# A change to a kernel

A Trainium2 kernel in raw Bass. Each change is traced through the code before it is run; then its result is given, and at the end why.

## The inputs

From the reference program:

~~~python
D_MODEL = 1024
BATCH = 1
SEQ = 1024
DEPTH = 1
DEC_BATCH = 8
DEC_SEQ = 8
PAST_LEN = 1024
PAGE_SIZE = 128
D_CONV = D_MODEL // 2
CONV_WIDTH = 3
N_HEADS = 8
HEAD_DIM = 64
D_ATT = N_HEADS * HEAD_DIM
D_FF = 4 * D_MODEL
Q_BLOCK = 128
RMS_EPS = 1e-6
SB_BIAS_INIT = -8.0
SPLIT_POINTS = (D_CONV, 2 * D_CONV, 3 * D_CONV,
                3 * D_CONV + D_ATT, 3 * D_CONV + 2 * D_ATT, 3 * D_CONV + 3 * D_ATT,
                3 * D_CONV + 3 * D_ATT + D_MODEL)
D_IN = 3 * D_CONV + 3 * D_ATT + 2 * D_MODEL
kernel_name = "hybrid_shortconv_stickbreaking_step"
_drawn_inputs = setup_inputs
def setup_inputs(seed: int = 0) -> dict:
    key = jax.random.key(seed)
    ks = jax.random.split(key, 20)
    n_pages = PAST_LEN // PAGE_SIZE
    n_used = DEC_BATCH * n_pages
    n_pool = n_used + n_used // 4
    f32 = jnp.float32
    x_prompt = jax.random.normal(ks[0], (BATCH, SEQ, D_MODEL), f32)
    x_sample = jax.random.normal(ks[1], (DEC_BATCH, DEC_SEQ, D_MODEL), f32)
    cache_k = jax.random.normal(ks[2], (DEPTH, n_pool, PAGE_SIZE, N_HEADS, HEAD_DIM), f32)
    cache_v = jax.random.normal(ks[3], (DEPTH, n_pool, PAGE_SIZE, N_HEADS, HEAD_DIM), f32)
    state_conv = jax.random.normal(ks[4], (DEPTH, DEC_BATCH, CONV_WIDTH - 1, D_CONV), f32)
    page_table = jax.random.permutation(ks[5], n_pool)[:n_used].astype(jnp.int32).reshape(DEC_BATCH, n_pages)
    norm1_w = 1.0 + 0.02 * jax.random.normal(ks[6], (DEPTH, D_MODEL), f32)
    w_in = jax.random.normal(ks[7], (DEPTH, D_MODEL, D_IN), f32) * D_MODEL ** -0.5
    conv_w = jax.random.normal(ks[8], (DEPTH, CONV_WIDTH, D_CONV), f32) * CONV_WIDTH ** -0.5
    w_proj_conv = jax.random.normal(ks[9], (DEPTH, D_CONV, D_MODEL), f32) * D_CONV ** -0.5
    w_proj_attn = jax.random.normal(ks[10], (DEPTH, D_ATT, D_MODEL), f32) * D_ATT ** -0.5
    att_bias = SB_BIAS_INIT + 0.1 * jax.random.normal(ks[16], (DEPTH, N_HEADS), f32)
    w_out = jax.random.normal(ks[11], (DEPTH, D_MODEL, D_MODEL), f32) * D_MODEL ** -0.5
    norm2_w = 1.0 + 0.02 * jax.random.normal(ks[12], (DEPTH, D_MODEL), f32)
    w_up = jax.random.normal(ks[13], (DEPTH, D_MODEL, D_FF), f32) * D_MODEL ** -0.5
    w_down = jax.random.normal(ks[14], (DEPTH, D_FF, D_MODEL), f32) * D_FF ** -0.5
    norm_f_w = 1.0 + 0.02 * jax.random.normal(ks[15], (D_MODEL,), f32)
    return {"x_prompt": x_prompt, "x_sample": x_sample, "cache_k": cache_k, "cache_v": cache_v,
            "state_conv": state_conv, "page_table": page_table, "norm1_w": norm1_w, "w_in": w_in,
            "conv_w": conv_w, "w_proj_conv": w_proj_conv, "w_proj_attn": w_proj_attn,
            "att_bias": att_bias, "w_out": w_out,
            "norm2_w": norm2_w, "w_up": w_up, "w_down": w_down, "norm_f_w": norm_f_w}
def setup_inputs(seed=0):
    import zlib
    import numpy as np
    out = dict(_drawn_inputs(seed))
    spreads = {}
    factors = {'cache_k': 5.94,
     'cache_v': 4.694,
     'w_proj_attn': 4.687,
     'att_bias': 8.0,
     'norm2_w': 3.39,
     'norm_f_w': 2.846}
    for name, (base, spread) in spreads.items():
        noise = np.random.default_rng([zlib.crc32(name.encode()), seed]).standard_normal(out[name].shape)
        drawn = base * np.exp(spread * noise) if base else spread * noise
        out[name] = __import__('jax').numpy.asarray(drawn.astype(out[name].dtype))
    for name, factor in factors.items():
        out[name] = (out[name] * factor).astype(out[name].dtype)
    return out
~~~

## The kernel

This version passes the check below. Parts that the changes do not touch are left out, as marked.

~~~python
from contextlib import ExitStack
import collections
import itertools
import concourse.bass as bass
from concourse import mybir
F32 = mybir.dt.float32
F32R = mybir.dt.float32r
I32 = mybir.dt.int32
ALU = mybir.AluOpType
ACT = mybir.ActivationFunctionType
P = 128
EPS = 1e-6
Z_MAX = 40.0
MASKED = -1e30
Q, K, V, C, U, B = range(6)
GRAN = 4
# ... lines 17 to 23 stand in the diff
                 w_proj_conv, w_proj_attn, att_bias, w_out, norm2_w, w_up, w_down, norm_f_w,
                 y_prompt, y_sample, k_prompt, v_prompt, conv_prompt, k_sample, v_sample, conv_sample):
    _, SEQ, D = x_prompt.shape
    NSEQ, NEW, _ = x_sample.shape
    _, N_POOL, PAGE, NH, HD = cache_k.shape
    N_PAGES = page_table.shape[1]
    DC = state_conv.shape[3]
    D_FF = w_up.shape[2]
    SMP = NSEQ * NEW
    NTOK = SEQ + SMP
    KT = D // P
    NB = SEQ // P
    NPAIR = NH * HD // P
    PAST = N_PAGES * PAGE
    KEYS = PAST + SMP
    NQ = D_FF // D
    NITER = NSEQ // 2
    assert PAGE == P and 2 * HD == P and DC == NPAIR * P and NB == 8 and PAST == 8 * P and 2 * NEW * NSEQ == P
    CH = [(0, 364), (364, 728), (728, NTOK)]
    COL = {Q: 3 * DC, K: 3 * DC + D // 2, V: 3 * DC + D, C: DC, U: 2 * DC, B: 0}
# ... lines 44 to 50 left out
    kv_out = {K: (k_prompt.rearrange("o b a p h d -> p (o b a) (h d)"), k_sample.rearrange("o b t h d -> (o b t) (h d)")),
# ... lines 52 to 59 left out
    with ctx:
# ... lines 61 to 78 left out
        AT_CW = NPAIR * N_OLD
        AT_W2 = AT_CW + 3 * NPAIR
        N_COL = AT_W2 + KT
        cols = place("cols", [P, N_COL - AT_CW], F32)
        w2c = cols[:, AT_W2 - AT_CW:AT_W2 - AT_CW + KT]
# ... lines 84 to 90 left out
        WIDE = KT * NTOK
# ... lines 92 to 95 left out
        HW = SEQ + 2 * SMP
        r1l = r1 + 4 * KT * HW
        assert KT * (HW + SEQ) == 2 * WIDE
        mh, ml = place("mh", [P, KT * HW], F32R, r1), place("ml", [P, KT * SEQ], F32R, r1l)
        hh, hl = place("hh", [P, KT * HW], F32R, r1), place("hl", [P, KT * SEQ], F32R, r1l)
        r3 = cursor[0]
        br = place("br", [P, WIDE], F32)
# ... lines 103 to 105 left out
        qd = [place(f"qd{h}", [P, SEQ], F32R, r3 + (2 + h) * 4 * NTOK) for h in range(2)]
# ... lines 107 to 116 left out
        xn += [place(f"xn{1 + s}", [P, D], F32, r1l + (4 + s) * 4 * SEQ) for s in range(3)]
# ... lines 118 to 138 left out
        NV = 2 + SEQ + NSEQ * (2 + NEW)
        NZ, NT = 4, 2
        kx = [place("kx0", [P, NTOK], F32R)]
        vcu = place("vcu", [P, NV], F32)
        vhl = place("vhl", [P, NB * 2 * P], F32R)
        zc = [place(f"zc{s}", [P, SEQ], F32) for s in range(NZ)]
        sp = [place(f"sp{s}", [P, SEQ], F32) for s in range(2)]
# ... lines 146 to 152 left out
        qz = [place(f"qz{h}", [P, SEQ], F32R) for h in range(2)]
# ... lines 154 to 156 left out
        TILE = 4 * NEW
# ... lines 158 to 186 left out
        def sem(name, credit=0):
            s = ctx.enter_context(nc.semaphore(name))
            if credit:
                credits.append((s, credit))
            return s
# ... lines 192 to 206 left out
        evac_hi = sem("evac_hi")
        turn_full = sem("turn_full")
        turned_used = sem("turned_used")
        th_made, tl_made = sem("th_made"), sem("tl_made")
        z_full = sem("z_full")
        zc_ready = sem("zc_ready")
        exp_done, sp_made, suffix_made, arg_made, w_made = (sem(n) for n in ("exp_done", "sp_made", "suffix_made", "arg_made", "w_made"))
        stage_made = sem("stage_made")
        stage_out = [sem(f"stage_out{s}", 1) for s in range(2)]
        vh_made, v_made = sem("vh_made"), sem("v_made")
        otmp_made, o_made = sem("otmp_made"), sem("o_made")
# ... lines 218 to 223 stand in the diff
        qblk_zero, qblk_made = sem("qblk_zero"), sem("qblk_made")
        s_turned = sem("s_turned")
        kct_act, kct_dve = sem("kct_act"), sem("kct_dve")
        logits_done, sums_done = sem("logits_done"), sem("sums_done")
        new_z_read, s_zc = sem("new_z_read"), sem("s_zc")
        s_exp, s_sp, s_suffix, s_arg, s_w = (sem(n) for n in ("s_exp", "s_sp", "s_suffix", "s_arg", "s_w"))
        swt_made = sem("swt_made")
        so_full, so_copied, so_made = sem("so_full"), sem("so_copied"), sem("so_made")
        gate_done, gate_free = sem("gate_done"), sem("gate_free")
        gate_out = [sem(f"gate_out{s}") for s in range(2)]
        gate_in = [sem(f"gate_in{s}") for s in range(KT)]
# ... lines 235 to 249 left out
        UNITS = 2 * NB
        UNIT = [(h, t) for top in range(NB - 1, 0, -2) for h in range(2) for t in (top, top - 1)]
        def width(u):
            return (UNIT[u][1] + 1) * P
        def groups(u):
            n = width(u) // P
            return [(a, min(a + GRAN, n)) for a in range(0, n, GRAN)]
        def has(u):
            return 0 <= u < UNITS
        def is_pair_end(u):
            return has(u) and u % 2 == 1
        order = []
        pending, pending_from = [], [0]
        def turns_of(n):
# ... lines 264 to 272 stand in the diff
                order.append(("logits", i, n + 1))
            if n <= 1:
                if n >= 0:
                    order.append(("v_copy", i, n + 1))
                if n >= 0:
                    order.append(("suffix", i, n))
                order.append(("cap", i, n + 1))
                if n >= 0:
                    order.append(("weights", i, n))
                order.append(("softplus", i, n + 1))
            else:
                if has(n) and n > 2:
                    order.append(("softplus", i, n))
                for what in turns_of(n):
                    if what == "suffix" and has(n - 1) and n > 2:
                        order.append(("suffix", i, n - 1))
                    elif what == "low" and has(n - 3):
# ... lines 290 to 302 stand in the diff
                order.extend(("av", i, n - 3, j) for j in range(len(groups(n - 3))))
            if has(n - 2):
                order.extend(("turn", i, n - 2, j) for j in range(len(groups(n - 2))))
        FIRST, LAST = 2, UNITS + 3
        TAIL = UNITS - 4
        N_SHORT = 4
        N_LATE = 8
        AHEAD = 0.95
        def work(n):
            return 4 * P + sum(width(u) for u in (n + 1, n - 1, n - 2, n - 3) if has(u))
        def nothing():
            pass
        def head_pair(i):
            dense = iter([(k, c) for k in range(6) for c in range(3)])
            late = []
            upto = TAIL - 1
# ... lines 319 to 321 left out
            def dense_halves(n):
                seen = sum(work(m) for m in range(FIRST, n + 1))
                while n >= FIRST and len(late) < 2 * N_LATE and seen * 2 * N_LATE >= (len(late) + 1) * total * AHEAD:
# ... lines 325 to 328 left out
                    if late[-1][0] == "first_half" and chunk == (B, 0):
                        pending.extend(("conv", i, w) for w in range(3))
                        pending.extend(("b_out", i, c) for c in range(3))
                        pending_from[0] = n
            if i == 0:
# ... lines 334 to 345 left out
                half_of(Q, 0, 0)
                half_of(Q, 0, 1)
                turn_block(3)
                turn_block(4)
                half_of(K, 0, 0)
                turn_block(5)
                root(6)
                half_of(K, 0, 1)
                root(7)
                half_of(Q, 1, 0)
                turn_block(6)
                root(8)
                half_of(Q, 1, 1)
                turn_block(7)
                half_of(K, 1, 0)
                turn_block(8)
                half_of(K, 1, 1)
                for k, c in ((Q, 2), (K, 2)):
# ... lines 364 to 368 left out
            else:
# ... lines 370 to 378 left out
                for n in range(TAIL, LAST + 1):
                    unit_slot(i - 1, n, next_half if n < TAIL + N_SHORT else next_halves)
# ... lines 381 to 403 left out
        for n in range(TAIL, LAST + 1):
            unit_slot(NPAIR - 1, n, gate_half_step if n < TAIL + N_SHORT else gate_chunk)
        order.append(("p1_end",))
        order.extend(("load", "k", 0, g) for g in range(GRAN))
        N_BESIDE = 2 * (LAST + 1 - TAIL) - N_SHORT
# ... lines 409 to 443 left out
        for k, after in enumerate((0, 1, 1, 2, 2, 3, 3, 4)):
# ... lines 445 to 449 left out
        for h in range(N_BESIDE, N_GATE):
            order.append(next(gate_half))
            order.extend(beside.pop(h, ()))
# ... lines 453 to 459 left out
        HIGH = [e for e in DENSE if e[1] in (Q, K)]
        high_no = {e: n for n, e in enumerate(HIGH)}
        FIRST_BANK = {Q: (0, 0, 2), K: (1, 1, 1)}
        AFTER = {(Q, 1): (Q, 0), (K, 1): (K, 0), (K, 2): (K, 1), (V, 0): (Q, 1), (V, 1): (K, 2), (V, 2): (Q, 2)}
        def dense_bank(i, k, c):
            return FIRST_BANK[k][c] if i == 0 and k in (Q, K) else c
# ... lines 466 to 476 left out
        def chunk_read(eng, i, k, c):
            if k in (V, C):
                eng.wait_ge(dense_copied, i * 6 + 3 * (k - V) + c + 1)
            else:
                eng.wait_ge(dense_free, free_no[i, k, c] + 1 + 3)
        def bank_free(eng, i, k, c):
            if i == 0 and (k, c) in AFTER:
                chunk_read(eng, 0, *AFTER[k, c])
            elif i == 0 and k in (Q, K):
                pass
            elif k == Q:
                eng.wait_ge(dense_free, i * 12 + c + 1)
            else:
                chunk_read(eng, i, k - 1, c)
        def by_dve(t):
            return t % 2 == 1
        def kct_copied(eng, j, t):
            if by_dve(t):
                eng.wait_ge(kct_dve, j * (2 * GRAN) + (t + 1) // 2)
            else:
                eng.wait_ge(kct_act, j * (2 * GRAN) + t // 2 + 1)
        def kct_free(eng, j, t):
            group = j * GRAN + t // GRAN
            if group >= 2:
                eng.wait_ge(logits_done, group - 1)
        def key_use(j):
# ... lines 503 to 508 stand in the diff
            return i % 2 * NTOK
        def b_source(k):
            at = (k + 2) % NPAIR if k < NPAIR else k
            return slice(at * NTOK, at * NTOK + (NTOK if k < NPAIR else SEQ))
        def b_sample(tile):
            return blocks(tile, NTOK)[:, NPAIR:KT, SEQ:NTOK]
        T3 = [(0, 3 * P), (3 * P, 6 * P), (6 * P, NTOK)]
        PASSES = {-1: [((6, 7, 8), (0, 1)), ((0, 1, 2), (0, 1)), ((3, 4, 5), (0, 1))],
                  NQ - 1: [((0, 1, 2), (0, 1))]}
        for g in range(NQ - 1):
            PASSES[g] = [(tuple(range(6)), (0,)), (tuple(range(6)), (1,)), ((6, 7, 8), (0, 1))]
        LAST_BLOCKS = (3, 4, 5, 8, 6, 7)
        FINAL = (0, 1, 2) + LAST_BLOCKS
        def deep(g, p):
            return 3 - len(PASSES[g][p][1])
# ... lines 524 to 544 left out
        for g in range(NQ):
            tail += [(what, g, j, c) for j in range(2 if g == 0 else 0, KT) for c in range(3) for what in ("up", "relu")]
            for p in range(len(PASSES[g])):
                tail += [("rows", g, p, q) for q in range(KT // deep(g, p))]
# ... lines 549 to 561 left out
        for e in tail:
# ... lines 563 to 572 left out
            elif e[0] == "rows":
# ... lines 574 to 577 left out
                if q == KT // deep(g, p) - 1:
# ... lines 579 to 608 left out
        def _(sp_):
# ... lines 610 to 615 left out
            def halves(w, k0, col):
                return [w[:, k0 + 4 * s:k0 + 4 * s + 4, ds(col, P)] for s in range(2)]
# ... lines 618 to 623 left out
            def store_rows(i, tile, j):
# ... lines 625 to 628 left out
                if j < 2:
                    sp_.dma_start(prompt[:, j * GRAN:(j + 1) * GRAN, ds(i * P, P)], blocks(stage[s])).then_inc(stage_out[s], 16)
                else:
                    sp_.dma_start(sample[:, ds(i * P, P)], stage[s][0:SMP, 0:P]).then_inc(stage_out[s], 16)
            def in_tile(n):
# ... lines 634 to 639 left out
                else:
                    f = n - 6 * NPAIR - 2 * KT
                    weight_tile(n % 2, [wpc[:, 0:4, ds(f * P, P)], wpa[:, 0:4, ds(f * P, P)]], n + 1)
            def page_group(j, g, src, use):
                numbers = [sp_.value_load(pages[0:1, ds(j * (2 * N_PAGES) + g * GRAN + n, 1)]) for n in range(GRAN)]
                for n, page in enumerate(numbers):
                    sp_.dma_start(cache[g][:, n * NPAIR * P:(n + 1) * NPAIR * P].rearrange("p (o n) -> p o n", o=1),
                                  src[ds(page, 1), :, :].rearrange("o p n -> p o n")).then_inc(page_in[g], 16)
# ... lines 648 to 664 left out
            in_tile(Q)
            load_x(3)
            in_tile(K)
# ... lines 668 to 677 left out
            for e in order:
                if e[0] in ("dense", "first_half") and e[3] == 0:
                    in_tile(e[1] * 6 + e[2] + 2)
                elif e[0] == "k_out":
                    store_rows(e[1], K, e[2])
                    if e[2] == 1 and 0 < e[1] <= 2:
                        chunk_read(sp_, e[1] - 1, B, 2)
                        apart(sp_)
                        sp_.dma_start(convs[e[1] - 1], br[:, home(e[1] - 1):home(e[1] - 1) + NTOK]).then_inc(conv_out, 16)
# ... lines 687 to 694 left out
                elif e[0] == "p1_end":
                    with nc.allow_non_contiguous_dma(reason="small constants"):
                        for n in range(P // NEW):
                            sp_.dma_start(bias_s[n * NEW:(n + 1) * NEW, :],
                                          att_bias[:, n // 4 * 2 + n % 2:n // 4 * 2 + n % 2 + 1].to_broadcast([NEW, 1])).then_inc(bias_in, 16)
# ... lines 700 to 702 left out
                    for i in range(2):
                        sp_.dma_start(br[:, b_source(i)], convs[i]).then_inc(conv_in, 16)
                elif e[0] == "gates_back":
                    gates_back(e[1])
                elif e[0] == "load":
                    _, what, j, g = e
                    if what == "k":
# ... lines 710 to 725 left out
            def tail_views(tile):
# ... lines 727 to 730 left out
                if deep(g, p) == 1:
                    return [w[:, row + q, ds(512 * s, 512)] for s in range(2)]
                return [w[:, row + 2 * q + s, ds(512 * PASSES[g][p][1][0], 512)] for s in range(2)]
# ... lines 734 to 765 left out
        def _(pool):
# ... lines 767 to 789 left out
            def split_lo(s, t, behind=None):
                pool.wait_ge(w_hi, t + 1)
                if behind is not None:
                    pool.wait_ge(arg_made, behind[0] * UNITS + behind[1] + 1)
# ... lines 794 to 798 left out
            def cap_of(n):
                return ones[:, n * NEW:(n + 1) * NEW]
            for m in range(P // NEW):
                n = m // 2 % 2
                cap = cap_of(n) if m in (0, 2) else cap_of(2)
                step(g.memset(cap, 0.0))
                step(g.affine_select(out=cap, in_=cap, compare_op=ALU.is_gt, fill=1.0, base=-NEW * m,
                                     pattern=[[-1, NEW]], channel_multiplier=1))
                step(g.affine_select(out=cap, in_=cap, compare_op=ALU.is_ge, fill=1.0, base=NEW - 1 + NEW * m,
                                     pattern=[[0, NEW]], channel_multiplier=-1))
                if m not in (0, 2):
                    step(g.tensor_tensor(cap_of(n), cap_of(n), cap, ALU.mult))
            step(g.tensor_scalar(ones[:, 0:2 * NEW], ones[:, 0:2 * NEW], MASKED, Z_MAX, ALU.mult, ALU.add))
            step(g.memset(new_cap[:, :], MASKED))
            for j in range(NITER):
                for n in range(2):
                    at = j * SMP + (2 * j + n) * NEW
                    step(g.tensor_copy(new_cap[:, at:at + NEW], cap_of(n)))
            step(g.memset(ones[:, :], 1.0))
# ... lines 818 to 824 stand in the diff
            for n in range(4, 6 * NPAIR):
                split(n // 2, n % 2, (dense_done, 3 * (n - 2) + 3))
                split_lo(n % 2, n, unit_before(n))
            T0 = 3 * NPAIR
            def in_tile(n, used):
                split(n // 2, n % 2, used)
                split_lo(n % 2, n, unit_before(n) if n < 2 * T0 + 2 else None)
            G0 = 2 * T0
            for t in range(2 * KT):
                in_tile(G0 + t, (dense_done, P1_DENSE - 3 + 3 * t) if t < 2 else (gate_done, 3 * (t - 1)))
            for f in range(KT):
                in_tile(G0 + 2 * KT + f, (gate_done, 6 * KT - 3 + 3 * f) if f < 2 else (proj_done, 3 * (f - 1)))
            for n in range(len(TILES)):
# ... lines 838 to 843 left out
                high, low = by_hand(n)
# ... lines 845 to 847 left out
                g.tensor_copy(high[:, :], raw[n % 3][:, :]).then_inc(w_hi, 1)
                pool.wait_ge(w_hi, 2 * T1 + n + 1)
                apart(pool)
                g.tensor_tensor(low[:, :], raw[n % 3][:, :], f32(high[:, :]), ALU.subtract).then_inc(w_split, 1)
        @block.tensor
        def _(pe):
            mm, tr = nc.tensor.matmul, nc.tensor.transpose
            def product(out, w, lo_w, ks, mov_h, mov_l, cols, first=True, last=True):
                n = len(ks)
                for a, k in enumerate(ks):
                    x = slice(k * NTOK + cols[0], k * NTOK + cols[1])
# ... lines 859 to 875 left out
            def first_product():
                out, w = bank(dense_bank(0, Q, 0), 0, width_of(0)), CH[0]
# ... lines 878 to 911 left out
            for e in order:
# ... lines 913 to 935 left out
                elif e[0] == "gate":
# ... lines 937 to 939 left out
                    if half == 0:
                        pe.wait_ge(w_split, 6 * NPAIR + t + 1 + 2)
                        if d < 2:
                            chunk_read(pe, NPAIR - 1, B, d)
# ... lines 944 to 948 left out
                elif e[0] == "first_half":
                    _, i, k, c = e
                    if (i, k, c) == (0, Q, 0):
# ... lines 952 to 955 left out
                    if i == 0 and k == Q:
                        pe.wait_ge(xl_done, -(-CH[c][1] // P))
                    if i == 0 and (k, c) == (Q, 2):
# ... lines 959 to 964 left out
                elif e[0] == "k_out":
                    tb = turn_bank(e) * 512
                    chunk_read(pe, e[1], K, 2)
# ... lines 968 to 973 left out
                elif e[0] == "v_out":
                    tb = turn_bank(e) * 512
                    chunk_read(pe, e[1], V, 1 if e[2] == 0 else 2)
                    for b in range(GRAN * e[2], min(GRAN * e[2] + GRAN, NB + 1)):
                        n = P if b < NB else SMP
                        ins = tr(ps[0:n, tb + (b % GRAN) * P:tb + (b % GRAN) * P + P], vcu[:, b * P:b * P + n], ident[:, :])
                    ins.then_inc(turn_full, 1)
                elif e[0] == "logits":
# ... lines 982 to 985 left out
                    if u == 0:
                        chunk_read(pe, i, K, 2)
# ... lines 988 to 1114 left out
            def by_rows(g, b, h, k, w, lo_w, parts="high low"):
                t = step_no[g, b, h]
                if k == 0 and "high" in parts:
# ... lines 1118 to 1122 left out
                        pe.wait_ge(gated_a, 3 * KT - 1 + (t >= 4))
                high, low = (mh, ml) if g < 0 else (hh, hl)
                out, last = step_bank(t), k == KT - 1
                hi = high[:, k * HW + b * P:k * HW + b * P + P]
                if "high" in parts:
                    mm(out, hi, w, start=k == 0, stop=False)
                    if b < NB:
                        mm(out, low[:, k * SEQ + b * P:k * SEQ + b * P + P], w, start=False, stop=False)
                if "low" in parts:
                    return mm(out, hi, lo_w, start=False, stop=last)
            for e in tail:
# ... lines 1134 to 1140 stand in the diff
                    if g < 0:
                        if p == 0:
                            pe.wait_ge(m_lo, 3 * q + 3)
                        elif q == 0:
                            pe.wait_ge(m_lo, 3 * KT)
                    elif q == 0:
                        pe.wait_ge(h_lo, h_no[g, KT - 1, PASSES[g][p][0][-1] // 3] + 1)
# ... lines 1148 to 1160 stand in the diff
                elif e[0] == "block":
                    _, b, h = e
                    if (b, h) == (LAST_BLOCKS[0], 0):
                        pe.wait_ge(h_lo, len(h_no))
                    for k in range(KT):
                        high, low = by_hand(tile_no["rows", NQ - 1, 0, k])
                        ins = by_rows(NQ - 1, b, h, k, high[:, h * 512:h * 512 + 512], low[:, h * 512:h * 512 + 512])
                    ins.then_inc(step_done, 1)
                elif e[0] == "turn_y":
                    b = e[1]
                    n = rows_in(b)
# ... lines 1172 to 1193 left out
        def _(act):
# ... lines 1195 to 1197 left out
            def root(b):
# ... lines 1199 to 1206 left out
                A(r[0:n, 1:2], r[0:n, 0:1], ACT.Sqrt, scale=1.0 / D, bias=eps[0:n, 0:1]).then_inc(x_root, 1)
            def v_copy(i, c):
                a, z = CH[c]
                act.wait_ge(dense_done, dense_no[i, V, c] + 1)
                A(vcu[:, a:z], bank(c, 0, z - a), ACT.Copy).then_inc(dense_copied, 1)
            def evac(i, k, c):
                a, z = CH[c]
                src = bank(dense_bank(i, k, c), 0, (min(z, SEQ) if k == Q else z) - a)
                if k == Q:
                    z = min(z, SEQ)
                if k == V and c:
                    return
                if k in (Q, K):
                    act.wait_ge(dense_done, dense_no[i, k, c] + 1)
                    if k == Q and i:
                        act.wait_ge(z_full, i * UNITS)
                    for h in range(2):
                        r = slice(h * HD, h * HD + HD)
                        if k == K:
                            ins = A(kx[h][r, a:z], src[r], ACT.Copy)
                        else:
                            for to in range(2):
                                ins = A(qd[h][to * HD:to * HD + HD, a:z], src[r], ACT.Copy, scale=HD ** -0.5)
# ... lines 1230 to 1233 left out
                elif k == C:
# ... lines 1235 to 1238 left out
                    A(br[:, ds(home(i) + a, z - a)], src, ACT.Copy).then_inc(dense_copied, 1)
            def gate_evac(d):
# ... lines 1241 to 1244 left out
                A(gst[t % 2][:, a:z], bank(d % 2, 0, z - a), ACT.Copy).then_inc(gate_free, 1)
# ... lines 1246 to 1250 left out
            for e in order:
# ... lines 1252 to 1255 left out
                elif e[0] == "x_block":
# ... lines 1257 to 1259 left out
                    A(blocks(xh, NTOK)[:, :, b * P:b * P + n], blocks(ps[:, at:at + D])[:, :, 0:n], ACT.Copy).then_inc(xh_done, 1)
                elif e[0] == "x_root":
                    root(e[1])
                elif e[0] == "x_end":
                    act.wait_ge(cols_turned, 1)
                    A(ends[:, 0:AT_CW], bank(ZB, 0, AT_CW), ACT.Copy).then_inc(cols_made, 1)
                    A(cols[:, :], bank(ZB, AT_CW, N_COL), ACT.Copy).then_inc(cols_made, 1)
# ... lines 1267 to 1276 left out
                elif e[0] in ("k_out", "v_out"):
# ... lines 1278 to 1285 left out
                    tb = (TURN + turn_no[e] % 2) * 512
                    A(stage[s][0:n, 0:w], ps[0:n, tb:tb + w], ACT.Copy).then_inc(stage_made, 1)
                elif e[0] == "v_copy":
                    v_copy(e[1], e[2])
                elif e[0] == "softplus":
                    _, i, u = e
                    act.wait_ge(zc_ready, i * UNITS + u + 1)
                    A(sp[u % 2][:, 0:width(u)], zc[u % NZ][:, 0:width(u)], ACT.Exp).then_inc(exp_done, 1)
                    act.wait_ge(exp_done, i * UNITS + u + 1)
                    A(sp[u % 2][:, 0:width(u)], sp[u % 2][:, 0:width(u)], ACT.Ln, bias=1.0).then_inc(sp_made, 1)
                elif e[0] == "weights":
# ... lines 1297 to 1302 stand in the diff
                    n = both_turned((i, u), j)
                    x = UNIT[u][1] % 2 * P
                    act.wait_ge(turn_full, turn_no[e] + 1)
                    if u % 2 == 0 and n >= NT:
                        act.wait_ge(turned_used, n - NT + 1)
                    A(blocks(th[n % NT], 2 * P)[:, 0:z - a, x:x + P], blocks(bank(TURN + turn_no[e] % 2, 0, (z - a) * P)),
                      ACT.Copy).then_inc(th_made, 1)
                elif e[0] == "out":
                    _, i, u = e
                    h = UNIT[u][0]
                    act.wait_ge(turned_used, av_no[("av", i, u, len(groups(u)) - 1)] + 1)
# ... lines 1314 to 1316 left out
                    A(otmp[r, :], ps[o, AVB * 512:AVB * 512 + 2 * P], ACT.Copy).then_inc(otmp_made, 1)
                elif e[0] == "p1_end":
                    p1_over(act)
                    act.wait_ge(ends_turned, 1)
                    A(end_rows[:, :], ps[0:NPAIR * N_END, 2 * 512:2 * 512 + P], ACT.Copy).then_inc(end_rows_made, 1)
# ... lines 1322 to 1326 left out
                elif e[0] == "page":
                    _, j, t = e
                    if not by_dve(t):
                        kct_free(act, j, t)
                        act.wait_ge(s_turned, s_no[e] + 1)
                        A(blocks(kct[t // GRAN % 2][:, :], 512)[:, :, t % GRAN * P:(t % GRAN + 1) * P],
                          blocks(bank(TURN + s_no[e] % 2)), ACT.Copy).then_inc(kct_act, 1)
                elif e[0] == "b_split":
# ... lines 1335 to 1340 left out
                    A(bh[:, x], br[:, b_source(k)], ACT.Copy).then_inc(b_hi, 1)
                elif e[0] == "b_split_sample":
                    act.wait_ge(so_made, 2 * NITER)
                    A(b_sample(bh), b_sample(br), ACT.Copy).then_inc(b_hi, 1)
# ... lines 1345 to 1356 left out
                elif e[0] == "s_turn_w":
# ... lines 1358 to 1361 left out
                    A(swT[0:n, t * 512:t * 512 + w], ps[0:n, tb:tb + w], ACT.Copy).then_inc(swt_made, 1)
                elif e[0] == "s_new_sum":
                    _, j, n = e
                    act.wait_ge(so_full, j * 2 + n + 1)
                    A(so[n][:, :], ps[:, SUM[n] * 512:SUM[n] * 512 + P], ACT.Copy).then_inc(so_copied, 1)
            gate_evac(6 * KT - 1)
            for f in range(KT):
                for c in range(3):
# ... lines 1370 to 1373 left out
                    A(mh[:, f * HW + a:f * HW + z], gb[2 * f % KT][:, a:z], ACT.Copy).then_inc(m_hi, 1)
            act.preload_act_table_set("sqrt_and_others")
            squares = 0
            for e in tail:
                if e[0] == "norm":
# ... lines 1379 to 1382 left out
                    if b == NB:
                        A(x[0:SMP, :], x1[SMP:P, b * D:(b + 1) * D], ACT.Copy).then_inc(low_moved, 1)
# ... lines 1385 to 1387 left out
                    A(r[0:n, 1:2], r[0:n, 0:1], ACT.Sqrt, scale=1.0 / D, bias=eps[0:n, 0:1]).then_inc(n_root, 1)
                    act.wait_ge(n_rec, place_of[b] + 1)
                    A(x[0:n, :], own, ACT.Copy, scale=r[0:n, 2:3]).then_inc(n_scaled, 1)
                elif e[0] == "turn_y":
# ... lines 1392 to 1395 left out
                    for f in range(KT):
                        ins = A(yh[:, f * NTOK + b * P:f * NTOK + b * P + n], ps[:, at + f * P:at + f * P + n], ACT.Copy,
                                scale=w2c[:, f:f + 1])
                        if f % 4 == 3:
                            ins.then_inc(y_hi, 1)
                elif e[0] == "relu":
# ... lines 1402 to 1406 left out
                    A(hh[:, j * HW + a:j * HW + z], ts_[m % 2][:, 0:z - a], ACT.Copy).then_inc(h_hi, 1)
                elif e[0] == "wf_spread":
                    act.wait_ge(wf_in, 16)
                    act.wait_ge(y_lo, 2 * (NB + 1))
                    for h in range(2):
                        A(bank(6 + h), wfb[:, h * 512:h * 512 + 512], ACT.Copy).then_inc(wf_made, 1)
                elif e[0] == "final":
# ... lines 1414 to 1416 left out
                    if b == NB:
                        A(low_rows[0:SMP, :], x1[SMP:P, b * D:(b + 1) * D], ACT.Copy).then_inc(low_moved, 1)
# ... lines 1419 to 1424 left out
                    A(r[0:n, 1:2], r[0:n, 0:1], ACT.Sqrt, scale=1.0 / D, bias=eps[0:n, 0:1]).then_inc(f_root, 1)
                elif e[0] == "final_half":
# ... lines 1427 to 1432 left out
                    if h:
                        act.wait_ge(f_squared, squares)
                        act.wait_ge(f_half, 1)
                        A(r[:, 1:2], half_sums[:, 0:1], ACT.Sqrt, scale=1.0 / D, bias=half_sums[:, 1:2]).then_inc(f_root, 1)
        @block.vector
        def _(v):
# ... lines 1439 to 1441 left out
                V_.memset(f32(qz[h])[HD - h * HD:2 * HD - h * HD, :], 0.0).then_inc(qz_zero, 1)
            v.wait_ge(const_step, N_EARLY)
            V_.tensor_tensor(fold[:, :], ident[:, 0:HD], ident[:, HD:2 * HD], ALU.add).then_inc(fold_made, 1)
            def scale_rows(b):
                n, r = (P if b < NB else SMP), stat[b]
                v.wait_ge(x_root, b + 1)
                V_.reciprocal(r[0:n, 2:3], r[0:n, 1:2]).then_inc(x_rec, 1)
                v.wait_ge(x_rec, b + 1)
                for a, z in X_PARTS[b > 0]:
                    if b == 0:
                        v.wait_ge(w1_spread, z // 512)
# ... lines 1453 to 1459 stand in the diff
                if k in (V, C, B):
                    return
                v.wait_ge(dense_done, dense_no[i, k, c] + 1)
                at = home(i)
                if k == Q:
                    e = min(z, SEQ)
                    v.wait_ge(evac_hi, high_no[i, k, c] + 1)
                    if c == 2:
                        V_.tensor_scalar(qs[:, ds(i * SMP, SMP)], src[:, e - a:z - a], HD ** -0.5, None, ALU.mult).then_inc(qs_made, 1)
                    for h in range(2):
                        r = slice(h * HD, h * HD + HD)
                        ins = V_.scalar_tensor_tensor(out=qz[h][r, a:e], in0=src[r, 0:e - a], scalar=HD ** -0.5, in1=f32(qd[h][r, a:e]),
                                                      op0=ALU.mult, op1=ALU.subtract)
                    ins.then_inc(dense_free, 1)
                elif k == K:
                    v.wait_ge(evac_hi, high_no[i, k, c] + 1)
                    if c == 2:
                        V_.tensor_copy(ks[:, ds(i * SMP, SMP)], src[:, SEQ - a:z - a]).then_inc(ks_made, 1)
# ... lines 1478 to 1481 left out
                elif k == U:
                    if c == 0:
                        v.wait_ge(turn_full, turn_no[("v_out", i, 2)] + 1)
                        V_.memset(vcu[:, 0:2], 0.0).then_inc(pad_made, 1)
                        V_.tensor_copy(vcu[:, SB:NV].rearrange("p (b x) -> p b x", x=2 + NEW)[:, :, 0:2],
                                       ends[:, ds(i * N_OLD, N_OLD)].rearrange("p (b w) -> p b w", w=2)).then_inc(pad_made, 1)
                    e = min(z, SEQ)
                    chunk_read(v, i, C, c)
                    ins = V_.tensor_tensor(vcu[:, 2 + a:2 + e], ps[:, c * 512:c * 512 + e - a], br[:, ds(at + a, e - a)], ALU.mult)
                    if c == 2:
                        ins.then_inc(conv_step, 1)
                        x = c * 512 + e - a
                        ins = V_.tensor_tensor(vcu[:, SB:NV].rearrange("p (b x) -> p b x", x=2 + NEW)[:, :, 2:2 + NEW],
                                               ps[:, x:x + SMP].rearrange("p (b t) -> p b t", t=NEW),
                                               br[:, ds(at + SEQ, SMP)].rearrange("p (b t) -> p b t", t=NEW), ALU.mult)
                    ins.then_inc(dense_free, 1)
            def b_evac(i, c):
                a, z = CH[c]
                at = home(i)
                v.wait_ge(dense_done, dense_no[i, B, c] + 1)
                if c == 0:
                    v.wait_ge(conv_step, i * CONV_STEPS + CONV_STEPS)
# ... lines 1504 to 1525 stand in the diff
                        r = slice(h * HD, h * HD + HD)
                        own = n * 2 * NEW + h * NEW
                        dst = qblk[r, n * NPAIR * TILE:(n + 1) * NPAIR * TILE].rearrange("p (w x) -> p w x", x=TILE)[:, :, own:own + NEW]
                        src = qs[r, :].rearrange("p (w x) -> p w x", x=SMP)[:, :, ds(j * (2 * NEW) + n * NEW, NEW)]
                        V_.tensor_copy(dst, src).then_inc(qblk_made, 1)
            for e in order:
                i = e[1] if len(e) > 1 else 0
                if e[0] in ("dense", "first_half"):
                    n = dense_no[e[1:]]
                    if n > 0:
                        evac(*DENSE[n - 1])
# ... lines 1537 to 1549 left out
                elif e[0] == "conv":
                    conv(i, e[2])
                elif e[0] == "cap":
# ... lines 1553 to 1557 left out
                    bias = bias_p[:, ds(i * 2 + h, 1)]
                    if W > P:
                        V_.tensor_scalar(zc[u % NZ][:, 0:W - P], ps[:, ZB * 512:ZB * 512 + W - P], bias, Z_MAX, ALU.add, ALU.min)
                    V_.scalar_tensor_tensor(out=zc[u % NZ][:, W - P:W], in0=ps[:, ZB * 512 + W - P:ZB * 512 + W], scalar=bias,
                                            in1=diag_cap[:, :], op0=ALU.add, op1=ALU.min).then_inc(zc_ready, 1)
                elif e[0] == "suffix":
# ... lines 1564 to 1567 left out
                    V_.tensor_tensor_scan(rev, rev, rev, 0.0, ALU.add, ALU.bypass).then_inc(suffix_made, 1)
                    v.wait_ge(suffix_made, i * UNITS + u + 1)
                    V_.tensor_tensor(zc[u % NZ][:, 0:W], zc[u % NZ][:, 0:W], sp[u % 2][:, 0:W], ALU.subtract).then_inc(arg_made, 1)
                elif e[0] == "low":
# ... lines 1572 to 1579 left out
                elif e[0] == "v_split":
# ... lines 1581 to 1589 left out
                    else:
                        V_.tensor_copy(vs[:, ds(i * P, P)], stage[s][0:SMP, 0:P]).then_inc(v_made, 1)
                elif e[0] == "out":
# ... lines 1593 to 1596 left out
                    V_.tensor_tensor(br[r, ds(i * NTOK + (4 * NTOK + t // 2 * (2 * P)), 2 * P)], ps[r, AVB * 512:AVB * 512 + 2 * P],
                                     otmp[r, :], ALU.add).then_inc(o_made, 1)
                elif e[0] == "p1_end":
                    p1_over(v)
                    v.wait_ge(bias_in, 16 * (P // NEW))
# ... lines 1602 to 1613 left out
                elif e[0] == "s_cap":
# ... lines 1615 to 1617 left out
                    V_.scalar_tensor_tensor(out=zs_c[:, PAST:KEYS], in0=bank(TURN + s_no[new] % 2, 0, SMP), scalar=bias_s[:, 0:1],
                                            in1=new_cap[:, ds(j * SMP, SMP)], op0=ALU.add, op1=ALU.min).then_inc(new_z_read, 1)
                    V_.tensor_scalar(zs_c[:, 0:PAST], ps[:, ZB * 512:ZB * 512 + PAST], bias_s[:, 0:1], Z_MAX,
                                     ALU.add, ALU.min).then_inc(s_zc, 1)
                    if j + 1 < NITER:
                        own_q(j + 1)
                elif e[0] == "b_split":
                    x = b_part(e[1])
                    v.wait_ge(b_hi, e[1] + 1)
                    V_.tensor_tensor(bl[:, x], br[:, b_source(e[1])], f32(bh[:, x]), ALU.subtract).then_inc(b_lo, 1)
                elif e[0] == "b_split_sample":
                    v.wait_ge(b_hi, KT + 1)
                    V_.tensor_tensor(b_sample(bl), b_sample(br), f32(b_sample(bh)), ALU.subtract).then_inc(b_lo, 1)
                elif e[0] == "s_suffix":
# ... lines 1632 to 1634 left out
                    V_.tensor_tensor_scan(rev, rev, rev, 0.0, ALU.add, ALU.bypass).then_inc(s_suffix, 1)
                    v.wait_ge(s_suffix, j + 1)
                    V_.tensor_tensor(zs_c[:, :], zs_c[:, :], sp_s[:, :], ALU.subtract).then_inc(s_arg, 1)
                elif e[0] == "s_out":
                    _, j, n = e
                    v.wait_ge(s_turned, s_no[e] + 1)
                    for h in range(2):
                        r = slice(h * HD, h * HD + HD)
                        own = n * 2 * NEW + h * NEW
                        src = bank(TURN + s_no[e] % 2, 0, P)[r, :].rearrange("p (w x) -> p w x", x=TILE)[:, :, own:own + NEW]
                        dst = blocks(br[r, :], NTOK)[:, NPAIR:2 * NPAIR, ds(j * (2 * NEW) + (SEQ + n * NEW), NEW)]
                        ins = V_.tensor_copy(dst, src)
                    ins.then_inc(so_made, 1)
            def m_low(d):
                f, (a, z) = d // 3, CH[d % 3]
                v.wait_ge(m_hi, d + 1)
                m, e = gb[2 * f % KT], min(z, SEQ)
                ins = V_.tensor_tensor(ml[:, f * SEQ + a:f * SEQ + e], m[:, a:e], f32(mh[:, f * HW + a:f * HW + e]), ALU.subtract)
# ... lines 1653 to 1655 left out
            for d in range(3 * KT):
# ... lines 1657 to 1660 left out
                V_.tensor_tensor(gc, bank(2 + 2 * (d % 2), 0, z - a), gc, ALU.mult).then_inc(gated_c, 1)
                V_.tensor_tensor(ga, bank(3 + 2 * (d % 2), 0, z - a), ga, ALU.mult).then_inc(gated_a, 1)
# ... lines 1663 to 1666 left out
                V_.tensor_tensor(gc, gc, ga, ALU.add).then_inc(m_made, 1)
            m_low(3 * KT - 1)
            V_.memset(x1[SMP:P, NB * D:], 0.0).then_inc(low_zeroed, 1)
            def add_rows(g, b, h):
# ... lines 1671 to 1676 left out
                V_.tensor_tensor(x, step_bank(step_no[g, b, h]), x, ALU.add).then_inc(step_free, 1)
            def h_low(g, j, c):
                (a, z), m = T3[c], h_no[g, j, c]
                e = min(z, SEQ)
                v.wait_ge(h_hi, m + 1)
                ins = V_.tensor_tensor(hl[:, j * SEQ + a:j * SEQ + e], ts_[m % 2][:, 0:e - a], f32(hh[:, j * HW + a:j * HW + e]), ALU.subtract)
# ... lines 1683 to 1686 left out
            def add_low(b, low, count):
                v.wait_ge(low_moved, count)
                x = x1[0:SMP, b * D:(b + 1) * D]
                V_.tensor_tensor(x, x, low, ALU.add).then_inc(low_added, 1)
            def scale_part(b, x, part_of_w):
                r = stat[b]
                V_.scalar_tensor_tensor(out=x, in0=x, scalar=r[0:rows_in(b), 2:3], in1=part_of_w, op0=ALU.mult, op1=ALU.mult).then_inc(y_made, 1)
            late_low = []
            for e in tail:
                if e[0] not in ("up", "relu") and late_low:
                    h_low(*late_low.pop())
                if e[0] == "rows":
                    _, g, p, q = e
                    if q == KT // deep(g, p) - 1:
# ... lines 1701 to 1713 left out
                elif e[0] == "turn_y":
# ... lines 1715 to 1717 left out
                    for f in range(KT):
# ... lines 1719 to 1721 left out
                        ins = V_.scalar_tensor_tensor(out=yl[:, x], in0=ps[:, at + f * P:at + f * P + n], scalar=w2c[:, f:f + 1],
                                                      in1=f32(yh[:, x]), op0=ALU.mult, op1=ALU.subtract)
                        if f % 4 == 3:
                            ins.then_inc(y_lo, 1)
                elif e[0] == "relu":
                    _, g, j, c = e
                    (a, z), m, t = T3[c], h_no[e[1:]], step_no["up", g, j, c]
                    if j == KT - 1 and late_low:
                        h_low(*late_low.pop())
# ... lines 1731 to 1734 left out
                    if late_low:
                        h_low(*late_low.pop())
# ... lines 1737 to 1749 left out
                elif e[0] == "final_half":
                    _, b, h = e
                    r = stat[b]
                    if h == 0:
                        v.wait_ge(f_squared, len(FINAL))
                        V_.tensor_scalar(half_sums[:, 1:2], r[:, 0:1], 1.0 / D, EPS, ALU.mult, ALU.add).then_inc(f_half, 1)
# ... lines 1756 to 1784 left out
~~~

## The check

Each version is built for the chip and then run in the instruction-level simulator with its race detector on. The run must end, and the outputs must be finite and agree with the reference within bounds. A version can fail by a data race, a semaphore race, a deadlock, NaN or inf, wrong values, a read of memory that it has not written, or a refusal by the build. The simulator fills memory that was never written with NaN and refuses most reads of bytes that still belong to an earlier tile. The race detector takes semaphore waits and drains, with what follows from them, as order. Queue order serves between TensorE's matmuls and transposes, except in the row-tile case below; on another engine it does not order a compute instruction's write after an earlier compute instruction's read, whatever the distance. It also counts as data races, when nothing orders them, two engines on one PSUM bank and 32-partition quadrant, reads included; two matmuls from different row tiles of one tiling mode into one bank and quadrant; and two Pool instructions in which different Q7 cores both read or both write the same 16 partitions, the cores being counted from each operand's start partition. A wait on an engine's compute instruction covers its earlier compute instructions. Most reads of SBUF or PSUM bytes last written under another tensor's name are refused, padding included.

## Change 1, to the kernel above

~~~diff
--- before.py
+++ after.py
@@ -17,7 +17,7 @@
 N_CONST = 2
 N_COLS_IN = 6
 N_IDENT, N_EARLY, N_STEPS = 2, 5, 78
-CONV_STEPS = 7
+CONV_STEPS = 5
 def ds(start, size):
     return bass.ds(start, size)
 def hybrid_layer(nc, x_prompt, x_sample, cache_k, cache_v, state_conv, page_table, norm1_w, w_in, conv_w,
@@ -218,6 +218,7 @@
         qs_made, ks_made = sem("qs_made"), sem("ks_made")
         cols_in, cols_turned, cols_made = sem("cols_in"), sem("cols_turned"), sem("cols_made")
         pad_made, conv_step = sem("pad_made"), sem("conv_step")
+        tap_made = sem("tap_made")
         conv_out, conv_in, qz_zero = sem("conv_out"), sem("conv_in"), sem("qz_zero")
         ends_made, ends_turned, end_rows_made, ends_out = (sem(n) for n in ("ends_made", "ends_turned", "end_rows_made", "ends_out"))
         page_in = [sem(f"page_in{s}") for s in range(4)]
@@ -264,9 +265,11 @@
             if n == TAIL - 2:
                 return "low", "suffix", "cap"
             if n == TAIL - 1:
+                return "cap", "low", "out", "suffix"
+            if n < TAIL:
+                return "suffix", "low", "cap"
+            if n == TAIL + 1:
                 return "cap", "suffix", "low"
-            if n < TAIL or n == TAIL + 1:
-                return "suffix", "low", "cap"
             return "low", "cap", "suffix"
         def unit_slot(i, n, fill):
             if has(n + 1):
@@ -290,13 +293,17 @@
                         order.extend(("low", i, n - 3, j) for j in range(len(groups(n - 3))))
                     elif what == "cap" and has(n + 1):
                         order.append(("cap", i, n + 1))
+                    elif what == "out":
+                        order.append(("out", i, n - 4))
                 if has(n - 1) and n > 2:
                     order.append(("weights", i, n - 1))
             if n in (1, 2, 3):
                 order.append(("v_split", i, n - 1))
             if pending and n > pending_from[0]:
                 order.append(pending.pop(0))
-            if is_pair_end(n - 4):
+                if order[-1][0] == "conv" and order[-1][2] == 0:
+                    order.append(pending.pop(0))
+            if is_pair_end(n - 4) and "out" not in turns_of(n):
                 order.append(("out", i, n - 4))
             fill()
             if is_pair_end(n - 3):
@@ -503,6 +510,11 @@
             return 0 if j == 0 else 2 * j - 1
         def value_use(j):
             return 2 * NITER - 1 if j == NITER - 1 else 2 * j + 2
+        SB = 2 + SEQ
+        def taps(i, w):
+            outs = (br[:, ds(home(i), SEQ)], br[:, ds(home(i) + SEQ, SMP)].rearrange("p (b t) -> p b t", t=NEW))
+            ins_ = (vcu[:, w:w + SEQ], vcu[:, SB:NV].rearrange("p (b x) -> p b x", x=2 + NEW)[:, :, w:w + NEW])
+            return outs, ins_, cols[:, ds(i + w * NPAIR, 1)]
         def b_part(k):
             return slice(k * NTOK, k * NTOK + (NTOK if k < NPAIR else SEQ))
         def home(i):
@@ -818,7 +830,7 @@
             for s in range(2):
                 split(1, s, (dense_done, dense_no[0, s, 2] + 1))
                 split_lo(s, 2 + s)
-            behind = {Q: (-1, 7), K: (-1, 15), U: (0, 2), B: (0, 4)}
+            behind = {Q: (-1, 7), K: (-1, 13), U: (0, 2), B: (0, 4)}
             def unit_before(n):
                 i, k = divmod(n, 6)
                 return (i + behind[k][0], behind[k][1]) if k in behind else None
@@ -1134,7 +1146,8 @@
                 if e[0] == "rows":
                     _, g, p, q = e
                     n = tile_no[e]
-                    if deep(g, p) == 1:
+                    by_parts = deep(g, p) == 1 and q < KT - 1
+                    if by_parts:
                         pe.wait_ge(w_hi, 2 * T1 + n + 1)
                     else:
                         pe.wait_ge(w_split, base + n + 1)
@@ -1148,13 +1161,13 @@
                     high, low = by_hand(n)
                     for kk in range(deep(g, p)):
                         k = q * deep(g, p) + kk
-                        for parts in (("high", "low") if deep(g, p) == 1 else ("high low",)):
+                        for parts in (("high", "low") if by_parts else ("high low",)):
                             if parts == "low":
                                 pe.wait_ge(w_split, base + n + 1)
                             for b, h in itertools.product(*PASSES[g][p]):
                                 at = (h if deep(g, p) == 1 else kk) * 512
                                 ins = by_rows(g, b, h, k, high[:, at:at + 512], low[:, at:at + 512], parts)
-                                if k == KT - 1 and "low" in parts:
+                                if k == KT - 1:
                                     ins.then_inc(step_done, 1)
                     if k < KT - 1:
                         ins.then_inc(step_done, 1)
@@ -1297,6 +1310,12 @@
                     _, i, u = e
                     act.wait_ge(arg_made, i * UNITS + u + 1)
                     A(zc[u % NZ][:, 0:width(u)], zc[u % NZ][:, 0:width(u)], ACT.Exp).then_inc(w_made, 1)
+                elif e[0] == "conv" and e[2] == 0:
+                    i = e[1]
+                    chunk_read(act, i, U, 2)
+                    act.wait_ge(conv_step, i * CONV_STEPS + 1)
+                    for out, x in zip(*taps(i, 0)[:2]):
+                        A(out, x, ACT.Copy, scale=taps(i, 0)[2]).then_inc(tap_made, 1)
                 elif e[0] == "turn":
                     _, i, u, j = e
                     a, z = groups(u)[j]
@@ -1453,7 +1472,6 @@
                     x = xr[0:n, b * D + a:b * D + z]
                     V_.scalar_tensor_tensor(out=x, in0=x, scalar=r[0:n, 2:3], in1=ps[0:n, W1_BANK * 512 + a:W1_BANK * 512 + z],
                                             op0=ALU.mult, op1=ALU.mult).then_inc(x_scaled, 1)
-            SB = 2 + SEQ
             def evac(i, k, c):
                 a, z = CH[c]
                 src = bank(dense_bank(i, k, c), 0, z - a)
@@ -1504,22 +1522,19 @@
                 V_.tensor_tensor(br[:, ds(at + a, z - a)], bank(c, 0, z - a), br[:, ds(at + a, z - a)], ALU.mult).then_inc(dense_free, 1)
             def conv(i, w):
                 if w == 0:
-                    chunk_read(v, i, U, 2)
-                    v.wait_ge(pad_made, i * 2 + 2)
-                    v.wait_ge(conv_step, i * CONV_STEPS + 1)
+                    return
+                if w == 2:
                     V_.tensor_copy(ends[:, ds(i * 2 + AT_CW, 2)], vcu[:, SEQ:SEQ + 2]).then_inc(ends_made, 1)
                     V_.tensor_copy(ends[:, ds(i * N_OLD, N_OLD)].rearrange("p (b w) -> p b w", w=2),
                                    vcu[:, SB:NV].rearrange("p (b x) -> p b x", x=2 + NEW)[:, :, NEW:NEW + 2]).then_inc(ends_made, 1)
-                wc = cols[:, ds(i + w * NPAIR, 1)]
-                outs = (br[:, ds(home(i), SEQ)], br[:, ds(home(i) + SEQ, SMP)].rearrange("p (b t) -> p b t", t=NEW))
-                ins_ = (vcu[:, w:w + SEQ], vcu[:, SB:NV].rearrange("p (b x) -> p b x", x=2 + NEW)[:, :, w:w + NEW])
+                outs, ins_, wc = taps(i, w)
                 for q in range(2):
-                    if w == 0:
-                        op = V_.tensor_scalar(outs[q], ins_[q], wc, None, ALU.mult)
+                    if w == 1:
+                        v.wait_ge(tap_made, 2 * i + q + 1)
                     else:
-                        v.wait_ge(conv_step, i * CONV_STEPS + 1 + 2 * (w - 1) + q + 1)
-                        op = V_.scalar_tensor_tensor(out=outs[q], in0=ins_[q], scalar=wc, in1=outs[q], op0=ALU.mult, op1=ALU.add)
-                    op.then_inc(conv_step, 1)
+                        v.wait_ge(conv_step, i * CONV_STEPS + 1 + q + 1)
+                    V_.scalar_tensor_tensor(out=outs[q], in0=ins_[q], scalar=wc, in1=outs[q], op0=ALU.mult,
+                                            op1=ALU.add).then_inc(conv_step, 1)
             def own_q(j):
                 for n in range(2):
                     for h in range(2):
~~~

### Trace

1. Hunks in order.
   - `CONV_STEPS` goes from 7 to 5, and a semaphore `tap_made` is added.
   - `turns_of` changes at n = TAIL-1 = 11, where an "out" item is placed, and at n = 13.
   - `unit_slot` emits that "out", and pops the second pending item together with conv 0.
   - `SB` and `taps` move to the outer scope (`br`, `vcu`, `cols`).
   - Pool: `behind[K]` goes from 15 to 13.
   - PE rows: `by_parts` excludes q = KT-1, and the `step_done` condition loses its "low" test.
   - ACT gains conv tap 0. DVE conv returns at w = 0, and the `ends` copies move to w = 2.

2. `conv_step` count. U chunk 2 gives 1 through `ins.then_inc(conv_step, 1)`, w=1 gives 2, w=2 gives 2, so 5 per pair. For i=0, U makes 1, w=1 makes 2 and 3, and w=2 waits `1 + q + 1` = 2, 3 and makes 4, 5. `b_evac` waits 0*5+5 = 5. For i=3 the base is 15: U 16, w=1 17 and 18, w=2 waits 17 and 18, B waits 20. Each wait names its own producer.

3. `tap_made`: ACT issues two copies per pair, so pair i reaches 2i+1 and 2i+2. DVE w=1 waits `2 * i + q + 1`: 1, 2 for i=0 and 7, 8 for i=3. Only ACT increments it.

4. Does ACT see finished `vcu`, pads included, now that no one waits on `pad_made`? ACT runs `chunk_read(act, i, U, 2)`, which waits for the `dense_free` of DVE's last U instruction. The pad memset and the `ends` copy into `vcu` are earlier DVE instructions, and a wait covers those. The sample part is the very instruction that increments. Pads are closed.

5. ACT's write to `br` at home(i): its own C copies wrote those bytes, and DVE read them in U's `tensor_tensor`. ACT waits on that U evacuation, which itself waited on `dense_copied`. Both the write after write and the write after read are ordered. The Trainium skill's Vector page warns that queue drain does not protect a same-engine read after write. DVE w=1 reads `vcu`, which DVE wrote, yet waits only on `tap_made`. ACT raised that after waiting for U's completion, so the order follows through ACT.

6. `cols` is written by ACT and now read by ACT as `scale`. DVE's old conv read it with no cols wait in `conv`, and U's evacuation reads `ends` with none in its own lines, so the `cols_made` wait sits in DVE lines left out. Given such a wait before U's evacuation, ACT's wait on U carries it. The exact line is not printed. The operand form, a [P,1] fp32 scale, is the one used with `w2c`, and the ScalarE page allows pointer scales. Widths 1024 and 8x8 are legal in SBUF.

7. Who overwrites `vcu` next? ACT `v_copy(i+1, c)` waits on `dense_done` for V. PE's V product waits `chunk_read(i+1, K, c)`, whose DVE evacuation follows conv 1 and 2 of pair i. DVE w=1 waited for both taps, so ACT's tap reads are ordered too. The `ends` copies now sit at w=2: they read `vcu` and overwrite `ends` columns that U read, both ordered by the earlier `tap_made` wait. `ends_made` still totals two per pair.

8. Does popping conv 0 and conv 1 together put a `b_out` before its product? Widths in blocks are 8,7,8,7,6,5,6,5,4,3,4,3,2,1,2,1. `work(n)` for n=2..11 is 26,33,31,31,27,25,23,23,19,17. If the hidden `total` is that sum, it is 255, and a half costs 255*0.95/16 = 15.14. Running sums at n=7..11 are 173,196,219,238,255, giving 11,12,14,15,16 halves. The late chunks are the last 8, so B0's first half is number 11, at n=7. The pops are n=8 conv 0 and 1; n=9 conv 2; n=10, 11, 12 b_out 0, 1, 2. B0 is complete in slot 8, B1 in 9 and B2 in 11. Each precedes its `b_out`, so DVE does not block ahead of PE's product. U2's evacuation is triggered by B0's first half in slot 7, before conv 0 in slot 8.

9. Cyclic wait between ACT tap 0 and DVE w=1? ACT before it needs `weights` of unit 7, whose `suffix` is in the same slot earlier on DVE. DVE blocks on `tap_made` only after that. The orders agree and no cycle forms.

10. Slot 11: cap 12, low 8, out 7, suffix 10. Logits 12 are appended first. `zc[0]` was unit 8's, turned in slot 10. `av` of unit 7 is in slot 10, and the next `av`, of unit 9, comes after the fill of slot 12, so `out` still reads AVB before reuse. `is_pair_end(7)` holds, and the later append is suppressed by `"out" not in turns_of(n)`, so it occurs once. Slot 13: cap 14 uses `zc[2]`, and unit 10 was turned in slot 12. `softplus` 11 writes `sp[1]`, last read by suffix 9, which weights 9 on ACT waited for.

11. Pool K: waiting for unit 13 instead of 15 only loosens a delay. The slot reuse guard is `split`'s `dense_done` argument, unchanged. Suffix 13 is in slot 14, before K is needed.

12. PE rows. With deep 1 and q=7 the wait becomes `w_split`, and that low-part instruction follows the `w_hi` instruction on Pool. `by_rows` with "high low" returns the low matmul, with `stop=last` there. `step_done` is incremented once per (b, h). For q<7 the parts path never has k == KT-1, so dropping the "low" test adds nothing. Deep 2 is unaltered. Each (b, h) keeps its bank and its own start at k=0.

13. `SB` is now defined outside and is read by `taps` and `evac`. `home` is a closure resolved when called. The ACT loop sets its own `i`.

14. Forecast: no fault follows from the printed lines. The riskiest new access is ACT's tap 0 reading `vcu` and writing `br`, closed by `chunk_read(act, i, U, 2)` on one side and `v.wait_ge(tap_made, 2 * i + q + 1)` on the other. The residual risk is the unprinted `cols_made` wait and the unprinted `total`.

Verdict before the run: it passes the check (chance of passing: 86 in 100).

### Result

The version passed the check. It also gave the right result on a Trainium2 chip.

## Why change 1 passed

A near version failed with a semaphore race:

~~~text
SemaphoreRace: DVE (I-16551) waits for semaphore $155 conv_step >= 3, which can be met by Activation (I-14553) (incremented it to 3) and also by DVE (I-16549) (incremented it to 4): on hardware the wait may pass after either.
~~~

From that version to this one:

~~~diff
--- before.py
+++ after.py
@@ -18,5 +18,5 @@
 N_COLS_IN = 6
 N_IDENT, N_EARLY, N_STEPS = 2, 5, 78
-CONV_STEPS = 7
+CONV_STEPS = 5
 def ds(start, size):
     return bass.ds(start, size)
@@ -219,4 +219,5 @@
         cols_in, cols_turned, cols_made = sem("cols_in"), sem("cols_turned"), sem("cols_made")
         pad_made, conv_step = sem("pad_made"), sem("conv_step")
+        tap_made = sem("tap_made")
         conv_out, conv_in, qz_zero = sem("conv_out"), sem("conv_in"), sem("qz_zero")
         ends_made, ends_turned, end_rows_made, ends_out = (sem(n) for n in ("ends_made", "ends_turned", "end_rows_made", "ends_out"))
@@ -1315,5 +1316,5 @@
                     act.wait_ge(conv_step, i * CONV_STEPS + 1)
                     for out, x in zip(*taps(i, 0)[:2]):
-                        A(out, x, ACT.Copy, scale=taps(i, 0)[2]).then_inc(conv_step, 1)
+                        A(out, x, ACT.Copy, scale=taps(i, 0)[2]).then_inc(tap_made, 1)
                 elif e[0] == "turn":
                     _, i, u, j = e
@@ -1529,5 +1530,8 @@
                 outs, ins_, wc = taps(i, w)
                 for q in range(2):
-                    v.wait_ge(conv_step, i * CONV_STEPS + 1 + 2 * (w - 1) + q + 1)
+                    if w == 1:
+                        v.wait_ge(tap_made, 2 * i + q + 1)
+                    else:
+                        v.wait_ge(conv_step, i * CONV_STEPS + 1 + q + 1)
                     V_.scalar_tensor_tensor(out=outs[q], in0=ins_[q], scalar=wc, in1=outs[q], op0=ALU.mult,
                                             op1=ALU.add).then_inc(conv_step, 1)
~~~

The easiest place to break is the handover of tap 0 from ACT to DVE. The convolution's first write to `outs[q]` is now on ACT, while DVE reads and rewrites it for w=1.

In the near version both engines incremented `conv_step`. For pair 0, U brings it to 1 and ACT's two copies should bring it to 2 and 3. DVE's w=1, q=0 needs only 2, and its own increment can come before ACT's second copy finishes. So `conv_step >= 3`, pair 0's wait for w=1, q=1 (`1 + 2 * (w - 1) + q + 1`), could be met by ACT's sample copy or by DVE's own previous instruction. The message names these two incrementers for the wait. If DVE's came first, DVE could read the sample part of `br` before ACT wrote it.

Here `tap_made` is raised only by ACT: 1 and 2 for pair 0, 7 and 8 for pair 3. `v.wait_ge(tap_made, 2 * i + q + 1)` therefore means exactly copy q. `conv_step` is left to DVE alone, with five increments per pair, so `CONV_STEPS = 5` matches.

The other side is held by `chunk_read(act, i, U, 2)`: ACT reads `vcu` only after DVE's last U instruction, which covers the pads too. The deciding rule comes from the message: a wait must not be satisfiable by different unordered increments.

The trace in hindsight. The forecast was right. Steps 2 and 3 decided it: one semaphore per producing engine, with 2 and 3, then 4 and 5, on `conv_step`, and 1 to 8 on `tap_made`. Step 4 closed the reverse direction. Step 10 places unit 11's `softplus` beside slot 13; that fact belongs to slot 11. Step 6 rested on an unprinted `cols_made` wait, step 8 on an assumed `total`, and step 11's "before K is needed" on unprinted slots. The pass settles for this build that the order neither deadlocks nor races and that the `cols` reads are ordered; it does not show the value of `total`.

To carry over. When one step of a chain moves to another engine, count the shared semaphore with both engines' increments interleaved in every possible order; if a wait can be met by either, as `conv_step >= 3` could, that wait is a race, and one cure, taken here, is to give the moved step its own semaphore and recount the per-pair constant.
